# A change to a kernel

A Trainium2 kernel in Tile. Each change is traced through the code before it is run; then its result is given, and at the end why.

## The inputs

From the reference program:

~~~python
D_MODEL = 1024
BATCH = 1
SEQ = 2048
DEPTH = 1
GDN_HEADS = 8
GDN_HEAD_DIM = 128
GDN_WIDTH = GDN_HEADS * GDN_HEAD_DIM
GDN_CONV = 4
CHUNK = 64
CONV_WIDTH = 1024
SHORT_CONV = 3
MIX_WIDTH = GDN_WIDTH + CONV_WIDTH
EPS = 1e-6
PROJ_SPLITS = (
    3 * GDN_WIDTH,
    GDN_WIDTH,
    GDN_HEADS,
    GDN_HEADS,
    CONV_WIDTH,
    CONV_WIDTH,
    CONV_WIDTH,
    CONV_WIDTH,
)
PROJ_WIDTH = sum(PROJ_SPLITS)
kernel_name = "hybrid_gdn_shortconv_block"
_drawn_inputs = setup_inputs
def setup_inputs(seed: int = 0) -> dict:
    key = jax.random.key(seed)
    ks = jax.random.split(key, 12)
    f32 = jnp.float32
    x = jax.random.normal(ks[0], (BATCH, SEQ, D_MODEL), f32)
    norm_in_w = 1.0 + 0.02 * jax.random.normal(ks[1], (DEPTH, D_MODEL), f32)
    w_in = jax.random.normal(ks[2], (DEPTH, D_MODEL, PROJ_WIDTH), f32) * D_MODEL ** -0.5
    conv_qkv_w = jax.random.normal(ks[3], (DEPTH, GDN_CONV, 3 * GDN_WIDTH), f32) * GDN_CONV ** -0.5
    A_log = jnp.log(jax.random.uniform(ks[4], (DEPTH, GDN_HEADS), f32, minval=1.0, maxval=16.0))
    dt = jnp.exp(jax.random.uniform(ks[5], (DEPTH, GDN_HEADS), f32,
                                    minval=math.log(1e-3), maxval=math.log(1e-1)))
    dt_bias = dt + jnp.log(-jnp.expm1(-dt))
    gdn_norm_w = 1.0 + 0.02 * jax.random.normal(ks[6], (DEPTH, GDN_HEAD_DIM), f32)
    conv_w = jax.random.normal(ks[7], (DEPTH, SHORT_CONV, CONV_WIDTH), f32) * SHORT_CONV ** -0.5
    conv_b = 0.01 * jax.random.normal(ks[8], (DEPTH, CONV_WIDTH), f32)
    w_out = jax.random.normal(ks[9], (DEPTH, MIX_WIDTH, D_MODEL), f32) * MIX_WIDTH ** -0.5
    final_norm_w = 1.0 + 0.02 * jax.random.normal(ks[10], (D_MODEL,), f32)
    return {"x": x, "norm_in_w": norm_in_w, "w_in": w_in, "conv_qkv_w": conv_qkv_w,
            "A_log": A_log, "dt_bias": dt_bias, "gdn_norm_w": gdn_norm_w,
            "conv_w": conv_w, "conv_b": conv_b, "w_out": w_out,
            "final_norm_w": final_norm_w}
def setup_inputs(seed=0):
    import zlib
    import numpy as np
    out = dict(_drawn_inputs(seed))
    spreads = {}
    factors = {'norm_in_w': 2.811, 'gdn_norm_w': 7.763, 'conv_b': 8.0, 'final_norm_w': 2.923}
    for name, (base, spread) in spreads.items():
        noise = np.random.default_rng([zlib.crc32(name.encode()), seed]).standard_normal(out[name].shape)
        drawn = base * np.exp(spread * noise) if base else spread * noise
        out[name] = jnp.asarray(drawn.astype(out[name].dtype))
    for name, factor in factors.items():
        out[name] = (out[name] * factor).astype(out[name].dtype)
    return out
~~~

## The kernel

This version passes the check below.

~~~python
import math
from contextlib import ExitStack
import concourse.bass as bass
import concourse.tile as tile
from concourse import mybir
from concourse.masks import make_identity
from concourse._compat import with_exitstack
F32 = mybir.dt.float32
F32R = mybir.dt.float32r
F16 = mybir.dt.float16
I32 = mybir.dt.int32
AF = mybir.ActivationFunctionType
ALU = mybir.AluOpType
P = 128
EPS = 1e-6
NT4 = 6
SHIFT = (0, 3, 5)
PACE = 1.75
XL = (3, 3)
PAIR = (1,0)
END = (0,1)
WS = 4
NG = (2, 2)
TG = 2
WBEG = 2
PSUM = bass.MemoryType.PSUM
DRAM = bass.MemoryType.DRAM
@with_exitstack
def hybrid_layer_kernel(ctx, tc, x, norm_in_w, w_in, conv_qkv_w, A_log, dt_bias, gdn_norm_w,
                        conv_w, conv_b, w_out, final_norm_w, out):
    nc = tc.nc
    PE, ACT, DVE, POOL, SP = nc.tensor, nc.scalar, nc.vector, nc.gpsimd, nc.sync
    T, D = x.shape[-2], x.shape[-1]
    H = A_log.shape[-1]
    G = conv_b.shape[-1] // P
    KD = D // P
    HALF = T // 2
    BLK = min(512, HALF)
    NB = HALF // BLK
    NC = HALF // P
    CB = BLK // P
    KM = H + G
    NW = min(512, D)
    NN = D // NW
    R = H * NC
    xf = x[0]
    w_in, w_out = w_in[0], w_out[0]
    outf = out[0]
    w_in_v = w_in.rearrange("(k p) n -> p k n", p=P)
    w_out_v = w_out.rearrange("(k p) n -> p k n", p=P)
    colq, colk, colv, colz = 0, H * P, 2 * H * P, 3 * H * P
    colba = 4 * H * P
    colb = colba + 2 * H
    colc = colb + G * P
    colh = colc + G * P
    colzc = colh + G * P
    const = ctx.enter_context(tc.tile_pool(name="const", bufs=1))
    dram = ctx.enter_context(tc.tile_pool(name="dram", bufs=1, space=DRAM))
    psd = ctx.enter_context(tc.tile_pool(name="psd", bufs=2, space=PSUM))
    pst = ctx.enter_context(tc.tile_pool(name="pst", bufs=2, space=PSUM))
    psr = ctx.enter_context(tc.tile_pool(name="psr", bufs=2, space=PSUM))
    pso = ctx.enter_context(tc.tile_pool(name="pso", bufs=2, space=PSUM))
    def ps_dense():
        return psd.tile([P, 512], F32, tag="d", name="ps_d")
    def ps_t():
        return pst.tile([P, 512], F32, tag="t", name="ps_t")
    def ps_o():
        return pso.tile([P, 512], F32, tag="o", name="ps_o")
    def ps_r():
        return psr.tile([P, 512], F32, tag="r", name="ps_r")
    mixd = dram.tile([T // P, P, KM, P], F32, name="mixd")
    hp = ctx.enter_context(tc.tile_pool(name="hp", bufs=1))
    wst = ctx.enter_context(tc.tile_pool(name="wst", bufs=2))
    sm = ctx.enter_context(tc.tile_pool(name="sm", bufs=2))
    tp = ctx.enter_context(tc.tile_pool(name="tp", bufs=NT4))
    hd = ctx.enter_context(tc.tile_pool(name="hd", bufs=1))
    once = hd.tile([P, NC, P], F32, tag="vp", name="once")
    rows_a, rows_b, mid = once[:, 0, :], once[:, 1, :], once[:, 2, :]
    xt0 = []
    for i in range(0, CB, 2):
        x2 = hd.tile([P, 2, NC * P], F32, tag=("kq", "NA")[i // 2], name="x2", bufs=2)
        xt0 += [x2[:, 0, 0:D], x2[:, 1, 0:D]]
    raw0 = wst.tile([P, KD, P], F32, tag="wr", name="raw")
    nexpA = const.tile([P, H], F32, name="nexpA")
    dtb = const.tile([P, H], F32, name="dtb")
    n1, n2, n3 = 4 * 3 * H, 3 * G, G
    for i in range(CB):
        SP.dma_start(xt0[i], xf[i * P:(i + 1) * P, :])
        if i == 0:
            SP.dma_start(rows_b[0:KD, :], norm_in_w[0].rearrange("(t c) -> t c", c=P))
            SP.dma_start(rows_b[KD:KD + 1, :], gdn_norm_w)
    SP.dma_start(raw0, w_in_v[:, :, colk:colk + P])
    ident = const.tile([P, P], F32, name="ident")
    make_identity(nc, ident)
    ones = const.tile([P, P], F32, name="ones")
    POOL.memset(ones, 1.0)
    incl = const.tile([P, P], F32, name="incl")
    POOL.affine_select(out=incl, in_=ones, pattern=[[1, P]], compare_op=ALU.is_ge, fill=0.0,
                       base=0, channel_multiplier=-1)
    after = const.tile([P, P], F32, name="after")
    POOL.affine_select(out=after, in_=ones, pattern=[[-1, P]], compare_op=ALU.is_ge, fill=0.0,
                       base=-1, channel_multiplier=1)
    POOL.affine_select(out=mid, in_=ones, pattern=[[0, P]], compare_op=ALU.is_ge, fill=0.0,
                       base=P // 2 - 1, channel_multiplier=-1)
    cent = const.tile([P, P], F32, name="cent")
    DVE.tensor_tensor(cent, incl, mid, op=ALU.subtract)
    half_pow = const.tile([P, max(NC, 8)], F32, name="half_pow")
    POOL.memset(half_pow, 0.5)
    nhalf_pow = const.tile([P, max(NC, 8)], F32, name="nhalf_pow")
    POOL.memset(nhalf_pow, -0.5)
    cols_a = const.tile([P, P], F32, name="cols_a")
    cols_b = const.tile([P, KD + 1], F32, name="cols_b")
    pw = ps_t()
    PE.transpose(pw[:, 0:KD + 1], rows_b[0:KD + 1, :], ident[0:KD + 1, 0:KD + 1])
    DVE.tensor_copy(cols_b, pw[:, 0:KD + 1])
    expo = const.tile([P, 1], F32, name="expo")
    POOL.memset(expo, float("inf"))
    def pow2_below(out, sq, gain):
        r = sm.tile([P, 1], F32, tag="p2", name="p2")
        DVE.tensor_scalar(r, sq, 1e-30, None, op0=ALU.max)
        POOL.tensor_tensor(r, r, nhalf_pow[:, 0:1], op=ALU.pow)
        DVE.tensor_tensor(r.bitcast(I32), r.bitcast(I32), expo.bitcast(I32), op=ALU.bitwise_and)
        DVE.tensor_scalar(out, r, gain, None, op0=ALU.mult)
    cols_x = const.tile([P, KD], F32, name="cols_x")
    sx = const.tile([P, 1], F32, name="sx")
    isx = const.tile([P, 1], F32, name="isx")
    def scale_x():
        m = sm.tile([P, KD], F32, tag="m8", name="m8", bufs=1)
        DVE.tensor_tensor(m, cols_b[:, 0:KD], cols_b[:, 0:KD], op=ALU.mult)
        m1 = sm.tile([P, 1], F32, tag="m1", name="m1", bufs=1)
        DVE.tensor_reduce(m1, m, axis=mybir.AxisListType.X, op=ALU.max)
        pt = ps_t()
        PE.transpose(pt[0:1, 0:P], m1, ident)
        m2 = sm.tile([1, 1], F32, tag="m2", name="m2", bufs=1)
        DVE.tensor_reduce(m2, pt[0:1, 0:P], axis=mybir.AxisListType.X, op=ALU.max)
        pt = ps_t()
        PE.matmul(pt[:, 0:1], ones[0:1, :], m2, start=True, stop=True)
        pow2_below(sx, pt[:, 0:1], 256.0)
        DVE.reciprocal(isx, sx)
        DVE.tensor_scalar(cols_x, cols_b[:, 0:KD], sx, None, op0=ALU.mult)
    scale_x()
    def load_rows():
        SP.dma_start(nexpA, A_log.to_broadcast([P, H]))
        SP.dma_start(dtb, dt_bias.to_broadcast([P, H]))
        SP.dma_start(rows_a[0:n1, :], conv_qkv_w[0].rearrange("j (t c) -> (j t) c", c=P))
        SP.dma_start(rows_a[n1:n1 + n2, :], conv_w[0].rearrange("j (t c) -> (j t) c", c=P))
        SP.dma_start(rows_a[n1 + n2:n1 + n2 + n3, :], conv_b[0].rearrange("(t c) -> t c", c=P))
    def use_rows():
        n = n1 + n2 + n3
        pw = ps_t()
        PE.transpose(pw[:, 0:n], rows_a[0:n, :], ident[0:n, 0:n])
        DVE.tensor_copy(cols_a[:, 0:n], pw[:, 0:n])
        ACT.activation(nexpA, nexpA, AF.Exp)
        DVE.tensor_scalar(nexpA, nexpA, -1.0, None, op0=ALU.mult)
    def wq(j, t):
        i = j * 3 * H + t
        return cols_a[:, i:i + 1]
    def wc(j, t):
        i = n1 + j * G + t
        return cols_a[:, i:i + 1]
    def bc(t):
        i = n1 + n2 + t
        return cols_a[:, i:i + 1]
    gnw = cols_b[:, KD:KD + 1]
    fold = const.tile([P, P], F32, name="fold")
    DVE.tensor_tensor(fold[:, 0:32], ident[:, 0:32], ident[:, 32:64], op=ALU.add)
    DVE.tensor_tensor(fold[:, 0:32], fold[:, 0:32], ident[:, 64:96], op=ALU.add)
    DVE.tensor_tensor(fold[:, 0:32], fold[:, 0:32], ident[:, 96:128], op=ALU.add)
    for a in range(1, 4):
        DVE.tensor_copy(fold[:, a * 32:(a + 1) * 32], fold[:, 0:32])
    S_all = const.tile([P, H, P], F32, name="S_all")
    Wt = [const.tile([P, NC, P], F32, name=f"Wt{i}") for i in range(2)]
    for w in Wt:
        POOL.memset(w, 0.0)
    Vt = const.tile([P, NC, 64], F32, name="Vt")
    POOL.memset(Vt, 0.0)
    halo = const.tile([P, 3 * H, 3], F32, name="halo")
    POOL.memset(halo, 0.0)
    halo_c = const.tile([P, G, 2], F32, name="halo_c")
    POOL.memset(halo_c, 0.0)
    tasks = []
    clock = [0]
    done = set()
    def spawn(gen, wait=0):
        tasks.append([clock[0] + wait, gen])
    def slot():
        clock[0] += 1
        for t in list(tasks):
            if t[0] <= clock[0]:
                try:
                    t[0] = clock[0] + next(t[1])
                except StopIteration:
                    tasks.remove(t)
    def need(*keys):
        while not all(k in done for k in keys):
            yield 1
    held = []
    def hold():
        while held:
            yield 1
        held.append(1)
    live = [0]
    def room(n=1):
        while live[0] + n > NT4:
            yield 1
    def free4(n=1):
        live[0] -= n
    def t4(name):
        while live[0] >= NT4:
            slot()
        live[0] += 1
        return tp.tile([P, HALF + 3], F32, tag="t4", name=name)
    def sumsq(acc, src):
        junk = sm.tile([P, P], mybir.dt.bfloat16, tag="junk", name="junk")
        ACT.activation(junk, src, AF.Square, accum_out=acc)
    xs_all = [({}, {}), ({}, {})]
    def load_x(half, b):
        xt = []
        t0 = half * HALF + b * BLK
        if half == 0 and b == 0:
            xts[half, b] = xt0
            return
        if b == 0:
            for i in range(0, CB, 2):
                x2 = hd.tile([P, 2, NC * P], F32, tag=("kq", "NA")[i // 2], name="x2", bufs=2)
                xt += [x2[:, 0, 0:D], x2[:, 1, 0:D]]
            for i in range(CB):
                SP.dma_start(xt[i], xf[t0 + i * P:t0 + (i + 1) * P, :])
        else:
            for i in range(CB):
                yield from room()
                xt.append(t4("xx")[:, 0:D])
                SP.dma_start(xt[i], xf[t0 + i * P:t0 + (i + 1) * P, :])
        xts[half, b] = xt
    def norm_x(half, b):
        for xx in xts[half, b]:
            s2 = sm.tile([P, 2], F32, tag="s2", name="s2", bufs=4)
            nj = (D + 511) // 512
            if half == 0:
                junk = hd.tile([P, NC * P], F32, tag="E", name="junk")
                ACT.activation(junk[:, 0:D], xx, AF.Square, accum_out=s2[:, 0:1])
                nj = 0
            for j in range(nj):
                w = min(512, D - j * 512)
                junk = ps_t()
                ACT.activation(junk[:, 0:w], xx[:, j * 512:j * 512 + w], AF.Square,
                               accum_out=s2[:, j:j + 1])
            if half:
                yield NG[0]
            ss = s2[:, 0:1]
            if nj == 2:
                DVE.tensor_tensor(ss, ss, s2[:, 1:2], op=ALU.add)
            DVE.tensor_scalar(ss, ss, 1.0 / D, EPS, op0=ALU.mult, op1=ALU.add)
            rs = sm.tile([P, 1], F32, tag="rs", name="rs", bufs=4)
            POOL.tensor_tensor(rs, ss, nhalf_pow[:, 0:1], op=ALU.pow)
            if half:
                yield NG[1]
            DVE.tensor_scalar(xx, xx, rs, None, op0=ALU.mult)
    def put_x(half, b, k, pt):
        xh, xl = xs_all[half]
        hx = hp.tile([P, 2, BLK], F16, tag=f"x{k}_{b}", name="hx")
        hh, hl = hx[:, 0], hx[:, 1]
        ACT.activation(hh, pt[:, 0:BLK], AF.Copy, scale=cols_x[:, k:k + 1])
        DVE.scalar_tensor_tensor(hl, pt[:, 0:BLK], cols_x[:, k:k + 1], hh,
                                 op0=ALU.mult, op1=ALU.subtract)
        xh[k, b], xl[k, b] = hh, hl
    def trans_x(half, b):
        xt = xts.pop((half, b))
        for k in range(KD):
            pt = ps_t()
            for i in range(CB):
                PE.transpose(pt[:, i * P:(i + 1) * P], xt[i][:, k * P:(k + 1) * P], ident)
            put_x(half, b, k, pt)
            if k % TG == TG - 1:
                yield 1
        if b:
            free4(CB)
        done.add(("x", half, b))
    xts = {}
    def prep_x(half, b):
        if half and b == 0:
            yield from need(("rec", half * H - 2))
        yield from load_x(half, b)
        yield 2
        if half == 0:
            yield from need(("x", half, b - 1))
            yield 1
        yield from norm_x(half, b)
        if half == 0:
            yield 17
        else:
            if b:
                yield from need(("x", half, b - 1))
            yield from need(("free", half - 1, b))
        yield from trans_x(half, b)
    def first_x():
        for _ in load_x(0, 0):
            pass
        fetch(0)
        fetch(1)
        fetch(2)
        for i in range(2):
            for _ in norm_w(i):
                pass
        load_rows()
        pts = [(ps_dense, ps_t, ps_r, ps_o)[k // 2]() for k in range(KD)]
        for _ in norm_x(0, 0):
            pass
        for i, xx in enumerate(xts.pop((0, 0))):
            for k in range(KD):
                PE.transpose(pts[k][:, i * P:(i + 1) * P], xx[:, k * P:(k + 1) * P], ident)
        for _ in split(0):
            pass
        for k in range(KD):
            put_x(0, 0, k, pts[k])
        done.add(("x", 0, 0))
    raws, splits, scales = {}, {}, {}
    nscale = (4 * H + 4 * G) + 1
    wscale = const.tile([P, nscale, 2], F32, name="wscale")
    def norm_w(i):
        if i < len(cols) and cols[i][0] not in scales:
            n = len(scales)
            s_, inv = wscale[:, n, 0:1], wscale[:, n, 1:2]
            scales[cols[i][0]] = s_, inv
            ss = sm.tile([P, 1], F32, tag="wss", name="wss")
            junk = hp.tile([P, KD * P], mybir.dt.bfloat16, tag="r7", name="junk")
            ACT.activation(junk, raws[i].rearrange("p k c -> p (k c)"), AF.Square, accum_out=ss)
            yield 1
            pt = ps_t()
            PE.matmul(pt[:, 0:1], ones, ss, start=True, stop=True)
            pow2_below(s_, pt[:, 0:1], 8192.0)
            yield 1
            DVE.reciprocal(inv, s_)
            DVE.tensor_tensor(inv, inv, isx, op=ALU.mult)
    def fetch(i):
        if i < len(cols):
            col, ba = cols[i]
            if i == 0:
                raws[i] = raw0
                return
            raw = (hp.tile([P, KD, P], F32, tag="r0", name="raw") if i % 3 == 2 else
                   wst.tile([P, KD, P], F32, tag="wr", name="raw"))
            if ba:
                SP.dma_start(raw[:, :, 0:2 * H], w_in_v[:, :, colba:colba + 2 * H])
                POOL.memset(raw[:, :, 2 * H:P], 0.0)
            else:
                SP.dma_start(raw, w_in_v[:, :, col:col + P])
            raws[i] = raw
    def split(i):
        if i < len(cols):
            raw, (col, ba) = raws.pop(i), cols[i]
            s_ = scales[col][0]
            wh = wst.tile([P, KD, P], F16, tag="wl" if ba else "wh", name="wh")
            ACT.activation(wh, raw, AF.Copy, scale=s_)
            yield 1
            if i and cols[i - 1][1]:
                yield from need(("ba", i - 1))
            if ba:
                DVE.scalar_tensor_tensor(wh[:, :, 2 * H:4 * H], raw[:, :, 0:2 * H], s_,
                                         wh[:, :, 0:2 * H], op0=ALU.mult, op1=ALU.subtract)
                wl = None
            else:
                wl = wst.tile([P, KD, P], F16, tag="wl", name="wl")
                DVE.scalar_tensor_tensor(wl, raw, s_, wh, op0=ALU.mult, op1=ALU.subtract)
            splits[i] = (wh, wl, scales[col][1])
    cur = [0]
    def next_split():
        spawn(split(cur[0]), 1)
    def next_w(ahead=True):
        i = cur[0]
        cur[0] += 1
        while i not in splits:
            slot()
        w = splits.pop(i)
        fetch(i + 3)
        spawn(norm_w(i + 2), 2)
        if ahead:
            next_split()
        if i == len(cols) - 1:
            spawn(out_start())
        for b in range(NB):
            if i == ncol0 - XL[b]:
                spawn(prep_x(1, b))
        return w
    def dense(w, b, half):
        xh, xl = xs_all[half]
        wh, wl, inv = w
        while (0, b) not in xh:
            slot()
        ps = ps_dense()
        mm = []
        fr = not END[half] and (cur[0] == len(cols) or (half == 0 and cur[0] == ncol0))
        for k in range(KD):
            mm += [(wh, k, xh), (wh, k, xl)] + ([(wl, k, xh)] if wl is not None else [])
        for n, (w_, k, x_) in enumerate(mm):
            while (k, b) not in xh:
                slot()
            PE.matmul(ps[:, 0:BLK], w_[:, k, :], x_[k, b], start=n == 0, stop=n == len(mm) - 1)
            if n % 8 == 7 and n + 1 < len(mm):
                slot()
        if fr:
            done.add(("free", half, b))
        return ps[:, 0:BLK], inv
    def gates_block(half, w, b, rows):
        ps, inv = dense(w, b, half)
        ACT.activation(rows[0:4 * H, b * BLK:(b + 1) * BLK], ps[0:4 * H, :], AF.Copy, scale=inv[0:4 * H])
        slot()
    def gates_post(half, rows):
        pt = ps_t()
        for c in range(NC):
            PE.transpose(pt[:, c * 4 * H:(c + 1) * 4 * H], rows[0:4 * H, c * P:(c + 1) * P],
                         ident[0:4 * H, 0:4 * H])
        free4()
        ptv = pt[:, 0:NC * 4 * H].rearrange("p (c j) -> p c j", j=4 * H)
        lo = sm.tile([P, NC, 2 * H], F32, tag="lo", name="lo", bufs=1)
        DVE.tensor_copy(lo, ptv[:, :, 2 * H:4 * H])
        def small(name, bufs=1):
            return sm.tile([P, H, NC], F32, tag=name, name=name, bufs=bufs)
        tmp = sm.tile([P, 2 * H, NC], F32, tag="batmp", name="batmp", bufs=1)
        DVE.tensor_tensor(tmp.rearrange("p h c -> p c h"), ptv[:, :, 0:2 * H], lo, op=ALU.add)
        yield 1
        y = small("y")
        DVE.tensor_tensor(y, tmp[:, H:2 * H, :], dtb.unsqueeze(2).to_broadcast([P, H, NC]),
                          op=ALU.add)
        ab = small("ab")
        DVE.scalar_tensor_tensor(ab, y, -1.0, y, op0=ALU.mult, op1=ALU.max)
        beta = small("beta", 2)
        ACT.activation(beta, tmp[:, 0:H, :], AF.Exp, scale=-1.0)
        e = small("e")
        ACT.activation(e, ab, AF.Exp, scale=-1.0)
        yield 1
        DVE.tensor_scalar(ab, e, 2.0, None, op0=ALU.add)
        DVE.reciprocal(ab, ab)
        s = small("s")
        DVE.tensor_tensor(s, e, ab, op=ALU.mult)
        z = small("e")
        DVE.tensor_tensor(z, s, s, op=ALU.mult)
        p = small("poly")
        DVE.tensor_scalar(p, z, 1.0 / 15, 1.0 / 13, op0=ALU.mult, op1=ALU.add)
        yield 1
        for d in (11, 9, 7, 5, 3, 1):
            DVE.tensor_tensor(p, p, z, op=ALU.mult)
            DVE.tensor_scalar(p, p, 1.0 / d, None, op0=ALU.add)
        yield 1
        DVE.scalar_tensor_tensor(p, s, 2.0, p, op0=ALU.mult, op1=ALU.mult)
        DVE.scalar_tensor_tensor(p, y, 0.0, p, op0=ALU.max, op1=ALU.add)
        g = small("g")
        DVE.tensor_tensor(g, p, nexpA.unsqueeze(2).to_broadcast([P, H, NC]), op=ALU.mult)
        DVE.tensor_scalar(beta, beta, 1.0, None, op0=ALU.add)
        DVE.reciprocal(beta, beta)
        yield 1
        gv = g.rearrange("p h c -> p (h c)")
        yield from hold()
        pg = ps_t()
        for i, m in enumerate((incl, after, ones, cent)):
            PE.matmul(pg[:, i * R:(i + 1) * R], m, gv, start=True, stop=True)
        pr = pg[:, 4 * R:4 * R + 2 * P]
        PE.matmul(pr[0:R, 0:P], gv, cent, start=True, stop=True)
        PE.matmul(pr[0:R, P:2 * P], gv, incl, start=True, stop=True)
        yield 1
        dec = sm.tile([P, 3, H, NC], F32, tag="dec", name="dec")
        ACT.activation(dec.rearrange("p a h c -> p (a h c)"), pg[:, 0:3 * R], AF.Exp)
        ngc = small("ngc", 2)
        DVE.tensor_scalar(ngc.rearrange("p h c -> p (h c)"), pg[:, 3 * R:4 * R], -1.0, None,
                          op0=ALU.mult)
        grow = sm.tile([R, 2, P], F32, tag="grow", name="grow", bufs=1)
        DVE.tensor_copy(grow[:, 0, :], pr[0:R, 0:P])
        ACT.activation(grow[:, 1, :], pr[0:R, P:2 * P], AF.Exp)
        held.clear()
        yield 1
        gd = dram.tile([2, H, NC, P], F32, tag=f"gd{half}", name="gd")
        SP.dma_start(gd.rearrange("a h c i -> (h c) a i"), grow)
        gts[half] = (beta, dec, ngc, gd)
        done.add(("g", half))
    gts = {}
    def conv_post(half, h, t, raw, which, st):
        if half == 0:
            DVE.tensor_copy(halo[:, t, :], raw[:, HALF:HALF + 3])
        yield from room()
        acc = t4("cacc")[:, 0:HALF]
        DVE.tensor_scalar(acc, raw[:, 3:3 + HALF], wq(3, t), None, op0=ALU.mult)
        yield 1
        for j in (2, 1, 0):
            DVE.scalar_tensor_tensor(acc, raw[:, j:j + HALF], wq(j, t), acc,
                                     op0=ALU.mult, op1=ALU.add)
            if j == 0:
                free4()
            yield 1
        if which != "v":
            free4()
        if which == "v":
            ACT.activation(acc, acc, AF.Silu)
            st["v"] = acc
        else:
            ACT.activation(st["kq"][:, :, 0 if which == "k" else 1, :],
                           acc.rearrange("p (c i) -> p c i", i=P), AF.Silu)
        done.add((which, half, h))
    def conv_evac(half, t, raw, b, ps):
        if b == 0:
            raw[0] = t4("craw")
            if half == 0:
                DVE.memset(raw[0][:, 0:3], 0.0)
            else:
                DVE.tensor_copy(raw[0][:, 0:3], halo[:, t, :])
        ps, inv = ps
        ACT.activation(raw[0][:, 3 + b * BLK:3 + (b + 1) * BLK], ps, AF.Copy, scale=inv)
        slot()
    def conv_heads(half, h, whiches, st):
        ts = [{"k": H + h, "q": h, "v": 2 * H + h}[w] for w in whiches]
        raws_ = [[None] for _ in whiches]
        ws = [next_w(i == 0) for i in range(len(whiches))]
        for b in range(NB):
            for i, which in enumerate(whiches):
                ps = dense(ws[i], b, half)
                if i == 0 and b == NB - 1:
                    next_split()
                conv_evac(half, ts[i], raws_[i], b, ps)
                if b == NB - 1:
                    spawn(conv_post(half, h, ts[i], raws_[i][0], which, st), 0)
    def gates(half):
        wg = next_w()
        ig = cur[0] - 1
        rows = t4("rows")
        for b in range(NB):
            gates_block(half, wg, b, rows)
        done.add(("ba", ig))
        spawn(gates_post(half, rows), 1)
    def conv_head(half, h, which, st):
        t = {"k": H + h, "q": h, "v": 2 * H + h}[which]
        w = next_w()
        raw = [None]
        if which == "k" and h == 0:
            wg = next_w()
            ig = cur[0] - 1
        for b in range(NB):
            if which == "k" and h == 0 and b:
                gates_block(half, wg, b, rows)
                if b == NB - 1:
                    done.add(("ba", ig))
                    spawn(gates_post(half, rows), 1)
            conv_evac(half, t, raw, b, dense(w, b, half))
            if which == "k" and h == 0 and b == 0:
                rows = t4("rows")
                gates_block(half, wg, b, rows)
        spawn(conv_post(half, h, t, raw[0], which, st), 0)
    def wait_for(*keys):
        while not all(k in done for k in keys):
            slot()
    def head(half, h):
        idx = half * H + h
        if idx >= 2:
            wait_for(("rec", idx - 2))
        st = sts[h] = {"kq": hd.tile([P, NC, 2, P], F32, tag="kq", name="kq", bufs=2)}
        if h == 0 and PAIR[half]:
            conv_heads(half, h, "kq", st)
            gates(half)
        else:
            conv_head(half, h, "k", st)
        spawn(gdn(half, h, st), 1)
    def qvhead(half, h):
        if h or not PAIR[half]:
            conv_head(half, h, "q", sts[h])
        conv_head(half, h, "v", sts[h])
    def zhead(half, h, st):
        idx = half * H + h
        if idx:
            wait_for(*[("on", idx - 1, b) for b in range(NB)], ("mix", idx - 1))
        zs = hd.tile([P, HALF], F32, tag="zs", name="zs")
        w = next_w()
        for b in range(NB):
            ps, inv = dense(w, b, half)
            ACT.activation(zs[:, b * BLK:(b + 1) * BLK], ps, AF.Silu, scale=inv)
            slot()
        st["z"] = zs
        done.add(("z", half, h))
    def gdn(half, h, st):
        idx = half * H + h
        yield from need(("g", half))
        if idx:
            yield from need(("na", idx - 1))
        kq = st["kq"]
        beta, dec, ngc, gd = gts[half]
        E = hd.tile([P, NC, P], F32, tag="E", name="E")
        SP.dma_start(E, gd[0, h:h + 1].to_broadcast([P, NC, P]))
        yield 2
        POOL.affine_select(out=E, in_=E, pattern=[[0, NC], [1, P]], compare_op=ALU.is_ge,
                           fill=-1e30, base=0, channel_multiplier=-1)
        yield from need(("k", half, h))
        yield 1
        kss = sm.tile([P, NC], F32, tag="kss", name="kss")
        qss = sm.tile([P, 4 * NC], F32, tag="qss", name="qss")
        kst = hd.tile([P, NC, P], F32, tag="kst", name="kst", bufs=2)
        cj = sm.tile([P, NC], F32, tag="cj", name="cj")
        ce = sm.tile([P, NC], F32, tag="ce", name="ce")
        rn = sm.tile([P, NC], F32, tag="rn", name="rn")
        for b in range(NB):
            sl = slice(b * CB, (b + 1) * CB)
            yield from hold()
            pk = ps_t()
            for i in range(CB):
                PE.transpose(pk[:, i * P:(i + 1) * P], kq[:, b * CB + i, 0, :], ident)
            for i in range(CB):
                c = b * CB + i
                sumsq(kss[:, c:c + 1], pk[:, i * P:(i + 1) * P])
            yield 1
            DVE.tensor_scalar(rn[:, sl], kss[:, sl], EPS, None, op0=ALU.add)
            DVE.reciprocal(cj[:, sl], rn[:, sl])
            DVE.tensor_tensor(cj[:, sl], cj[:, sl], beta[:, h, sl], op=ALU.mult)
            DVE.tensor_tensor(ce[:, sl], cj[:, sl], dec[:, 1, h, sl], op=ALU.mult)
            DVE.tensor_tensor(kst[:, sl, :], pk[:, 0:BLK].rearrange("p (c i) -> p c i", i=P),
                              ce[:, sl].unsqueeze(2).to_broadcast([P, CB, P]), op=ALU.mult)
            held.clear()
            yield 2
        for c in range(NC):
            ACT.activation(E[:, c, :], E[:, c, :], AF.Exp, bias=ngc[:, h, c:c + 1])
            if c % 4 == 3:
                yield 1
        POOL.tensor_tensor(rn, rn, half_pow[:, 0:NC], op=ALU.pow)
        yield from need(("q", half, h))
        yield 1
        NA = hd.tile([P, NC, 2, P], F32, tag="NA", name="NA", bufs=2)
        for c0 in range(0, NC, 2):
            pq = ps_t()
            for i in range(2):
                c = c0 + i
                PE.matmul(pq[:, i * 256:(i + 1) * 256], kq[:, c, 0, :],
                          kq[:, c].rearrange("p a i -> p (a i)"), start=True, stop=True)
            for i in range(2):
                c = c0 + i
                DVE.scalar_tensor_tensor(
                    NA[:, c], pq[:, i * 256:(i + 1) * 256].rearrange("p (a i) -> p a i", a=2),
                    cj[:, c:c + 1], E[:, c, :].unsqueeze(1).to_broadcast([P, 2, P]),
                    op0=ALU.mult, op1=ALU.mult)
            yield 1
        done.add(("na", idx))
        if idx:
            yield from need(("w", idx - 1))
        nd = dram.tile([4, NC, 32, 32], F32, tag="nd", name="nd", bufs=2)
        for a in range(4):
            r0 = a * 32
            SP.dma_start(nd[a].rearrange("c r x -> r c x"), NA[r0:r0 + 32, :, 0, r0:r0 + 32])
        yield 1
        npart = 4 * NC
        nb = hd.tile([npart, 32, 32], F32, tag="nb", name="nb")
        SP.dma_start(nb.rearrange("p r x -> p (r x)"), nd.rearrange("a c r x -> (a c) (r x)"))
        W = Wt[idx % 2]
        spawn(invert(nb, W, ("w", idx)), WBEG)
        if idx:
            yield from need(("rec", idx - 1))
        qs = hd.tile([P, NC, P], F32, tag="qs", name="qs")
        SP.dma_start(qs, gd[1, h:h + 1].to_broadcast([P, NC, P]))
        vp = hd.tile([P, NC, P], F32, tag="vp", name="vp")
        DVE.transpose(vp, kq[:, :, 1, :])
        ACT.activation(vp, vp, AF.Square)
        yield 1
        DVE.tensor_reduce(qss, vp.rearrange("p c (a i) -> p (c a) i", i=32), axis=mybir.AxisListType.X, op=ALU.add)
        yield from need(("v", half, h))
        yield 2
        vT = st["v"]
        for b in range(NB):
            sl = slice(b * CB, (b + 1) * CB)
            pv = ps_t()
            for i in range(CB):
                c = b * CB + i
                PE.transpose(pv[:, i * P:(i + 1) * P], vT[:, c * P:(c + 1) * P], ident)
            DVE.tensor_tensor(vp[:, sl, :], pv[:, 0:BLK].rearrange("p (c i) -> p c i", i=P),
                              rn[:, sl].unsqueeze(2).to_broadcast([P, CB, P]), op=ALU.mult)
            yield 1
        free4()
        DVE.tensor_tensor(qs, qs, kq[:, :, 1, :], op=ALU.mult)
        yield from need(("w", idx))
        V = Vt
        for a, q0 in ((0, 0), (2, 0), (1, 32)):
            r0 = a * 32
            DVE.transpose(V[r0:r0 + 32, :, q0:q0 + 32], W[r0:r0 + 32, :, r0:r0 + 32])
        yield 1
        Q = hd.tile([P, NC, 64], F32, tag="Q", name="Q")
        N1 = NC * 32
        pqs = {}
        for a in (0, 2):
            p0, p1 = a * 32, a * 32 + 32
            pq = pqs[a] = ps_t()
            for c in range(NC):
                PE.matmul(pq[p1:p1 + 32, c * 32:(c + 1) * 32], NA[p0:p0 + 32, c, 0, p1:p1 + 32],
                          V[p0:p0 + 32, c, 0:32], start=True, stop=True)
            ACT.activation(Q[p1:p1 + 32, :, 0:32],
                           pq[p1:p1 + 32, 0:N1].rearrange("p (c i) -> p c i", i=32), AF.Copy)
        yield 1
        for a in (0, 2):
            p0, p1 = a * 32, a * 32 + 32
            pq = ps_t()
            for c in range(NC):
                PE.matmul(pq[p0:p0 + 32, c * 32:(c + 1) * 32], Q[p1:p1 + 32, c, 0:32],
                          W[p1:p1 + 32, c, p1:p1 + 32], start=True, stop=True)
                if a == 0:
                    PE.matmul(pq[p1:p1 + 32, c * 32:(c + 1) * 32], W[p1:p1 + 32, c, p1:p1 + 32],
                              Q[p1:p1 + 32, c, 0:32], start=True, stop=True)
            DVE.tensor_copy(W[p0:p0 + 32, :, p1:p1 + 32],
                            pq[p0:p0 + 32, 0:N1].rearrange("p (c i) -> p c i", i=32))
            if a == 0:
                ACT.activation(V[p1:p1 + 32, :, 0:32],
                               pq[p1:p1 + 32, 0:N1].rearrange("p (c i) -> p c i", i=32), AF.Copy)
        yield 1
        pq = ps_t()
        for c in range(NC):
            PE.matmul(pq[64:128, c * 64:(c + 1) * 64], NA[0:64, c, 0, 64:128], V[0:64, c, :],
                      start=True, stop=True)
        ACT.activation(Q[64:128], pq[64:128, 0:NC * 64].rearrange("p (c i) -> p c i", i=64), AF.Copy)
        yield 1
        pq = ps_t()
        for c in range(NC):
            PE.matmul(pq[0:64, c * 64:(c + 1) * 64], Q[64:128, c, :], W[64:128, c, 64:128],
                      start=True, stop=True)
        DVE.tensor_copy(W[0:64, :, 64:128], pq[0:64, 0:NC * 64].rearrange("p (c i) -> p c i", i=64))
        yield 1
        S = S_all[:, h, :]
        for b in range(NB):
            po = pso.tile([P, CB, P], F32, tag="o", name="po")
            for i in range(CB):
                c = b * CB + i
                first = half == 0 and c == 0
                r = sm.tile([P, P], F32, tag="r", name="r")
                if first:
                    DVE.tensor_scalar(r, vp[:, c, :], -1.0, None, op0=ALU.mult)
                else:
                    pa = ps_r()
                    PE.matmul(pa[:, 0:P], kq[:, c, 0, :], S, start=True, stop=True)
                    DVE.scalar_tensor_tensor(r, pa[:, 0:P], dec[:, 0, h, c:c + 1], vp[:, c, :],
                                             op0=ALU.mult, op1=ALU.subtract)
                    PE.matmul(po[:, i, :], S, qs[:, c, :], start=True, stop=False)
                yield 1
                pu = ps_r()
                PE.matmul(pu[:, 0:P], W[:, c, :], r, start=True, stop=True)
                u = sm.tile([P, P], F32, tag="u", name="u")
                ACT.activation(u, pu[:, 0:P], AF.Copy)
                yield 1
                pe = ps_r()
                PE.matmul(pe[:, 0:P], kst[:, c, :], u, start=True, stop=True)
                if first:
                    DVE.tensor_copy(S, pe[:, 0:P])
                else:
                    DVE.scalar_tensor_tensor(S, S, dec[:, 2, h, c:c + 1], pe[:, 0:P],
                                             op0=ALU.mult, op1=ALU.add)
                PE.matmul(po[:, i, :], u, NA[:, c, 1, :], start=first, stop=True)
                yield 1
            if b == NB - 1:
                done.add(("rec", idx))
            spawn(gdn_post(half, h, b, po, qss, st), 1)
    def gdn_post(half, h, b, po, qss, st):
        idx = half * H + h
        nq = CB * 4
        sl = slice(b * nq, (b + 1) * nq)
        osq = hd.tile([P, nq, 32], F32, tag="osq", name="osq")
        on = hd.tile([P, nq, 32], F32, tag="on", name="on")
        pov = po.rearrange("p c (a i) -> p (c a) i", i=32)
        ACT.activation(osq, pov, AF.Square)
        yield 2
        DVE.transpose(on, osq)
        op = sm.tile([P, nq], F32, tag="op", name="op")
        DVE.tensor_reduce(op, on, axis=mybir.AxisListType.X, op=ALU.add)
        DVE.scalar_tensor_tensor(op, qss[:, sl], EPS * P * P, op, op0=ALU.mult, op1=ALU.add)
        yield 2
        pt = ps_t()
        PE.matmul(pt[:, 0:nq], fold, op, start=True, stop=True)
        oss = sm.tile([P, nq], F32, tag="oss", name="oss")
        DVE.tensor_scalar(oss, pt[:, 0:nq], 1.0 / P, EPS * EPS * P, op0=ALU.mult, op1=ALU.add)
        POOL.tensor_tensor(oss, oss, nhalf_pow[:, 0:1].to_broadcast([P, nq]), op=ALU.pow)
        yield 7
        DVE.transpose(osq, oss.unsqueeze(2).to_broadcast([P, nq, 32]))
        DVE.tensor_tensor(on, pov, osq, op=ALU.mult)
        done.add(("on", idx, b))
        yield from need(("z", half, h))
        yield 2
        zs = st["z"]
        zb = zs[:, b * BLK:(b + 1) * BLK]
        DVE.scalar_tensor_tensor(zb, on.rearrange("p a i -> p (a i)"), gnw, zb, op0=ALU.mult, op1=ALU.mult)
        yield 2
        t0 = half * NC + b * CB
        SP.dma_start(mixd[t0:t0 + CB, :, h, :].rearrange("t p i -> p t i"),
                     zb.rearrange("p (t i) -> p t i", i=P))
        if b == NB - 1:
            done.add(("mix", idx))
    def invert(nb, W, key):
        npart = 4 * NC
        tmp = hd.tile([npart, 16 * 16], F32, tag="nbt", name="nbt")
        cost = 0.0
        for m in range(30, 0, -1):
            n = 31 - m
            tv = tmp[:, 0:m * n].rearrange("p (r x) -> p r x", x=n)
            POOL.tensor_tensor(tv, nb[:, 0:m, m:m + 1].to_broadcast([npart, m, n]),
                               nb[:, m:m + 1, m + 1:32].to_broadcast([npart, m, n]), op=ALU.mult)
            POOL.tensor_tensor(nb[:, 0:m, m + 1:32], nb[:, 0:m, m + 1:32], tv, op=ALU.subtract)
            cost += 5.0e-3 * m * n + 0.2
            if cost > PACE:
                cost -= PACE
                yield 1
        POOL.memset(nb.rearrange("p r x -> p (r x)")[:, 0:1024:33], -1.0)
        wd = dram.tile([4, NC, 32, 32], F32, tag="wd", name="wd", bufs=2)
        yield 2
        SP.dma_start(wd.rearrange("a c r x -> (a c) (r x)"), nb.rearrange("p r x -> p (r x)"))
        yield 1
        for a in range(4):
            r0 = a * 32
            SP.dma_start(W[r0:r0 + 32, :, r0:r0 + 32], wd[a].rearrange("c r x -> r c x"))
        yield 3
        done.add(key)
    cst = {}
    def conv_a(half, g):
        cs = t4("cs")
        w = next_w()
        for b in range(NB):
            ps, inv = dense(w, b, half)
            ACT.activation(cs[:, b * BLK:(b + 1) * BLK], ps, AF.Copy, scale=inv)
            slot()
        w = next_w()
        pp = t4("pp")
        if half == 0:
            DVE.memset(pp[:, 0:2], 0.0)
        else:
            DVE.tensor_copy(pp[:, 0:2], halo_c[:, g, :])
        for b in range(NB):
            ps, inv = dense(w, b, half)
            DVE.scalar_tensor_tensor(pp[:, 2 + b * BLK:2 + (b + 1) * BLK], ps, inv,
                                     cs[:, b * BLK:(b + 1) * BLK], op0=ALU.mult, op1=ALU.mult)
            slot()
        y = cst[g] = t4("yy")[:, 0:HALF]
        def taps():
            if half == 0:
                DVE.tensor_copy(halo_c[:, g, :], pp[:, HALF:HALF + 2])
            DVE.tensor_scalar(y, pp[:, 2:2 + HALF], wc(2, g), bc(g), op0=ALU.mult, op1=ALU.add)
            for j in (1, 0):
                yield 1
                DVE.scalar_tensor_tensor(y, pp[:, j:j + HALF], wc(j, g), y,
                                         op0=ALU.mult, op1=ALU.add)
            free4(2)
            done.add(("y", half, g))
        spawn(taps())
    def conv_b_(half, g, last):
        y = cst[g]
        def gate(b, ps):
            while ("y", half, g) not in done:
                slot()
            ps, inv = ps
            DVE.scalar_tensor_tensor(y[:, b * BLK:(b + 1) * BLK], ps, inv,
                                     y[:, b * BLK:(b + 1) * BLK], op0=ALU.mult, op1=ALU.mult)
            slot()
        def silu(b, ps):
            ps, inv = ps
            ACT.activation(zc[:, b * BLK:(b + 1) * BLK], ps, AF.Silu, scale=inv)
            slot()
        if last:
            zc = t4("zc")[:, 0:HALF]
        w = next_w()
        if last:
            w2 = next_w(False)
            for b in range(NB):
                ps = dense(w, b, half)
                if b == NB - 1:
                    next_split()
                gate(b, ps)
                ps = dense(w2, b, half)
                done.add(("free", half, b))
                silu(b, ps)
        else:
            for b in range(NB):
                gate(b, dense(w, b, half))
            w = next_w()
            zc = t4("zc")[:, 0:HALF]
            for b in range(NB):
                silu(b, dense(w, b, half))
        def fin():
            DVE.tensor_tensor(y, y, zc, op=ALU.mult)
            yield 9
            SP.dma_start(mixd[half * NC:(half + 1) * NC, :, H + g, :].rearrange("t p i -> p t i"),
                         y.rearrange("p (t i) -> p t i", i=P))
            free4(2)
        spawn(fin())
    NT = T // P
    KH = KM // 2
    NPR = NT // 2
    hptag = [(f"r{i}",) for i in range(1, 8)]
    hptag += [(f"x{k}_{b}", f"x{k + 1}_{b}") for b in range(NB) for k in range(0, KD, 2)] + [("r0",)]
    assert NW <= BLK and KM <= len(hptag) and KM <= 2 * NC and KM % 2 == 0 and NT % 2 == 0
    wtile, wraw, mixs, mraw, part = {}, {}, {}, {}, {}
    stat = const.tile([P, NN, NT], F32, name="stat")
    wseq = [(n, k) for n in range(NN) for k in range(0, KM, 2)]
    jobs = [(n, t) for n in range(NN) for t in range(NT)]
    resbuf = {}
    def load_wo(i):
        if i < len(wseq):
            n, k = wseq[i]
            if i % 4 < 2:
                raw = wst.tile([P, KD, P], F32, tag="wr", name="wor").rearrange("p k c -> p (k c)")
            else:
                raw = wst.tile([P, KD, P], F32, tag="wh", name="wor").rearrange("p k c -> p (k c)")
            raw = raw[:, 0:2 * NW].rearrange("p (k c) -> p k c", k=2)
            SP.dma_start(raw, w_out_v[:, k:k + 2, n * NW:(n + 1) * NW])
            wraw[i] = raw
    wi = [0, 0]
    def split_wo():
        i, s_ = divmod(wi[0], 2)
        wi[0] += 1
        n, k = wseq[i]
        k += s_
        raw = wraw[i][:, s_, :]
        if len(hptag[k]) == 1:
            ab = hp.tile([P, 2, NW], F32R, tag=hptag[k][0], name="wo")
            a, b = ab[:, 0], ab[:, 1]
        else:
            a, b = [hp.tile([P, NW], F32R, tag=t, name="wo1") for t in hptag[k]]
        ACT.activation(a, raw, AF.Copy)
        DVE.tensor_tensor(b, raw, a, op=ALU.subtract)
        wtile[n, k] = (a, b)
        if s_ == 1:
            load_wo(i + 4)
    def load_mix(j, h):
        if j < len(jobs):
            yield from room()
            mr = t4("mr")[:, 0:KH * P].rearrange("p (k i) -> p k i", i=P)
            SP.dma_start(mr, mixd[jobs[j][1], :, h * KH:(h + 1) * KH, :])
            mraw[j, h] = mr
    def split_mix(j, h):
        if j < len(jobs):
            mm = hd.tile([P, 2, KH, P], F32R, tag=("kq", "NA")[h], name="mm", bufs=2)
            mr = mraw.pop((j, h))
            ACT.activation(mm[:, 0], mr, AF.Copy)
            yield 1
            DVE.tensor_tensor(mm[:, 1], mr, mm[:, 0], op=ALU.subtract)
            free4()
            mixs[j, h] = mm
            yield from load_mix(j + 2, h)
    def load_res(j):
        if j < len(jobs):
            n, t = jobs[j]
            if n < NN - 1:
                key = t // 2
                if key not in resbuf:
                    tg = ("E", "qs", "vp", "kst", "kst", "zs", "wl", "wl")[key]
                    if tg == "zs":
                        rt = hd.tile([P, HALF], F32, tag="zs", name="res")
                    elif tg == "wl":
                        rt = wst.tile([P, KD, P], F32, tag=tg, name="res")
                        rt = rt.rearrange("p a b -> p (a b)")
                    else:
                        rt = hd.tile([P, NC, P], F32, tag=tg, name="res", bufs=2 if tg == "kst" else 1)
                        rt = rt.rearrange("p a b -> p (a b)")
                    resbuf[key] = rt
                xx = resbuf[key][:, (t % 2) * NW:(t % 2 + 1) * NW]
            else:
                xx = hd.tile([P, NW], F32, tag=("on", "Q", "nb")[t % 3], name="xo")
            SP.dma_start(xx, xf[t * P:(t + 1) * P, n * NW:(n + 1) * NW])
            part[t, n] = xx
    def finish(j, ps):
        n, t = jobs[j]
        xx = part[t, n]
        DVE.tensor_tensor(xx, ps, xx, op=ALU.add)
        yield 1
        junk = ps_t()[:, 0:NW]
        ACT.activation(junk, xx, AF.Square, accum_out=stat[:, n, t:t + 1])
        if n < NN - 1:
            load_res(j + 2)
            return
        yield 1
        ss = stat[:, 0, t:t + 1]
        for m in range(1, NN):
            DVE.tensor_tensor(ss, ss, stat[:, m, t:t + 1], op=ALU.add)
        DVE.tensor_scalar(ss, ss, 1.0 / D, EPS, op0=ALU.mult, op1=ALU.add)
        POOL.tensor_tensor(ss, ss, nhalf_pow[:, 0:1], op=ALU.pow)
        yield 1
        for m in range(NN):
            xx = part[t, m]
            DVE.scalar_tensor_tensor(xx, xx, ss, fnw[:, m * NW:(m + 1) * NW],
                                     op0=ALU.mult, op1=ALU.mult)
            SP.dma_start(outf[t * P:(t + 1) * P, m * NW:(m + 1) * NW], xx)
        load_res(j + 2)
    def mix1():
        yield from split_mix(0, 1)
        yield from split_mix(1, 1)
    def out_start():
        load_wo(0)
        load_wo(1)
        yield from load_mix(0, 0)
        yield from load_mix(1, 0)
        yield from load_mix(0, 1)
        yield from load_mix(1, 1)
        yield 2
        yield from need(("rec", 2 * H - 2))
        yield from split_mix(0, 0)
        yield from need(("free", 1, 0), ("rec", 2 * H - 1))
        yield from split_mix(1, 0)
        for i in range(WS):
            split_wo()
            yield 1
        done.add("mix0")
    plan = []
    for half in range(2):
        convs = [(f, half, g) for g in range(G) for f in ("ca", "cb")]
        for i in range(H):
            plan.append(("k", half, i))
            plan.append(("qv", half, i))
            if i:
                plan.append(("z", half, i - 1))
            n = 1 if (half == 1 and i in SHIFT) or (half == 0 and i == H - 1 and END[0]) else 2
            plan += convs[:n]
            convs = convs[n:]
        if END[half]:
            plan += convs[:-1]
            plan.append(("z", half, H - 1))
            plan += convs[-1:]
        else:
            plan.append(("z", half, H - 1))
            plan += convs
    cols = []
    for kind, half, i in plan:
        if kind == "k":
            cols.append((colk + i * P, False))
            if i == 0:
                cols += [(colq, False), (colba, True)] if PAIR[half] else [(colba, True)]
        elif kind == "qv":
            cols += [(c + i * P, False) for c in ((colq, colv) if i or not PAIR[half] else (colv,))]
        elif kind == "z":
            cols.append((colz + i * P, False))
        elif kind == "ca":
            cols += [(c + i * P, False) for c in (colc, colh)]
        elif kind == "cb":
            cols += [(c + i * P, False) for c in (colb, colzc)]
        if half == 0:
            ncol0 = len(cols)
    first_x()
    spawn(prep_x(0, 1))
    slot()
    def rows_task():
        yield 2
        use_rows()
    spawn(rows_task())
    sts = {}
    for n, (kind, half, i) in enumerate(plan):
        if kind == "k":
            head(half, i)
        elif kind == "qv":
            qvhead(half, i)
        elif kind == "z":
            zhead(half, i, sts[i])
        elif kind == "ca":
            conv_a(half, i)
        elif kind == "cb":
            conv_b_(half, i, END[half] and (n + 1 == len(plan) or plan[n + 1][1] != half))
    wait_for("mix0")
    load_wo(2)
    load_wo(3)
    load_res(0)
    load_res(1)
    for pr in range(len(jobs) // 2):
        j0, j1 = 2 * pr, 2 * pr + 1
        n = jobs[j0][0]
        if pr == 1:
            fnw = t4("fnw")[:, 0:D]
            SP.dma_start(fnw, final_norm_w.rearrange("(a d) -> a d", a=1).to_broadcast([P, D]))
        pool = (ps_dense, ps_r)[pr % 2]
        pss = [pool()[:, 0:NW], pool()[:, 0:NW]]
        last = pr % NPR == NPR - 1
        for k in range(KM):
            while (n, k) not in wtile or (pr % NPR == 0 and n == 0 and k + 2 < KM and (n, k + 2) not in wtile):
                split_wo()
            h, kk = divmod(k, KH)
            while (j0, h) not in mixs or (j1, h) not in mixs:
                slot()
            def mm3(j, ps, k):
                mm = mixs[j, k // KH]
                kk = k % KH
                wh, wl = wtile[n, k]
                PE.matmul(ps, mm[:, 0, kk, :], wh, start=k == 0, stop=False)
                PE.matmul(ps, mm[:, 0, kk, :], wl, start=False, stop=False)
                PE.matmul(ps, mm[:, 1, kk, :], wh, start=False, stop=k == KM - 1)
            mm3(j0, pss[0], k)
            if pr < len(jobs) // 2 - 1:
                mm3(j1, pss[1], k)
            if last and n < NN - 1:
                split_wo()
            if k == 1:
                if pr == 0:
                    spawn(mix1())
                else:
                    spawn(split_mix(j0, 1), 1)
                    spawn(split_mix(j1, 1), 2)
            if k == KH + 1:
                spawn(split_mix(j0 + 2, 0), 1)
                spawn(split_mix(j1 + 2, 0), 2)
            slot()
        spawn(finish(j0, pss[0]), 1)
        if pr == len(jobs) // 2 - 1:
            for k in range(KM):
                mm3(j1, pss[1], k)
                slot()
        spawn(finish(j1, pss[1]), 2)
    while tasks:
        slot()
    keep_order(tc)
def keep_order(tc):
    last = {}
    dep = mybir.DependencyInfo(mybir.DependencyClass.NoSync, mybir.DependencyReason.DATA)
    E = mybir.EngineType
    for i in list(tc.nc.cur_bb.bb.instructions):
        if i.engine in (E.PE, E.Activation, E.DVE, E.Pool, E.SP):
            if i.engine in last:
                tc.add_manual_dep(i, last[i.engine].name, dep, reason="order")
            last[i.engine] = i
_INS = ["x", "norm_in_w", "w_in", "conv_qkv_w", "A_log", "dt_bias", "gdn_norm_w", "conv_w", "conv_b",
        "w_out", "final_norm_w"]
def kernel(**inputs):
    import numpy as _np
    import concourse.bacc as _bacc
    import concourse.tile as _tile
    from concourse import mybir as _mybir
    from concourse.bass_utils import run_bass_kernel_spmd as _run
    nc = _bacc.Bacc("TRN2", target_bir_lowering=False, num_devices=1)
    arrays, args = {}, []
    for name in _INS:
        a = _np.ascontiguousarray(inputs[name])
        arrays[f"in_{name}_dram"] = a
        args.append(nc.dram_tensor(f"in_{name}_dram", a.shape, _mybir.dt.from_np(a.dtype),
                                   kind="ExternalInput").ap())
    shape = inputs["x"].shape
    args.append(nc.dram_tensor("out_0_dram", shape, _mybir.dt.from_np(_np.dtype("float32")),
                               kind="ExternalOutput").ap())
    with _tile.TileContext(nc) as tc:
        hybrid_layer_kernel(tc, *args)
    r = _run(nc, [arrays], core_ids=[0])
    return r.results[0]["out_0_dram"]
~~~

## The check

Each version is built for the chip and then run in the instruction-level simulator with its race detector on. The run must end, and the outputs must be finite and agree with the reference within bounds. A version can fail by a data race, a semaphore race, a deadlock, NaN or inf, wrong values, a read of memory that it has not written, or a refusal by the build. The simulator fills memory that was never written with NaN and refuses most reads of bytes that still belong to an earlier tile. Tile gives a tile its slot at its first write; tiles of one tag take their slots in the order in which the code first writes them, while other ready work may be reordered; a deadlock over slots is found when the kernel is built. The race detector takes semaphore waits and drains, with what follows from them, as order. Queue order serves between TensorE's matmuls and transposes, except in the row-tile case below; on another engine it does not order a compute instruction's write after an earlier compute instruction's read, whatever the distance. It also counts as data races, when nothing orders them, two engines on one PSUM bank and 32-partition quadrant, reads included; two matmuls from different row tiles of one tiling mode into one bank and quadrant; and two Pool instructions in which different Q7 cores both read or both write the same 16 partitions, the cores being counted from each operand's start partition. A wait on an engine's compute instruction covers its earlier compute instructions. Most reads of SBUF or PSUM bytes last written under another tensor's name are refused, padding included.

## Change 1, to the kernel above

~~~diff
--- before.py
+++ after.py
@@ -299,9 +299,6 @@
         fetch(0)
         fetch(1)
         fetch(2)
-        for i in range(2):
-            for _ in norm_w(i):
-                pass
         load_rows()
         pts = [(ps_dense, ps_t, ps_r, ps_o)[k // 2]() for k in range(KD)]
         for _ in norm_x(0, 0):
@@ -309,11 +306,21 @@
         for i, xx in enumerate(xts.pop((0, 0))):
             for k in range(KD):
                 PE.transpose(pts[k][:, i * P:(i + 1) * P], xx[:, k * P:(k + 1) * P], ident)
+        nw = norm_w(0)
+        next(nw)
+        for k in (2, 3):
+            put_x(0, 0, k, pts[k])
+        next(nw)
+        for k in (0, 1):
+            put_x(0, 0, k, pts[k])
+        for _ in nw:
+            pass
         for _ in split(0):
             pass
-        for k in range(KD):
+        for k in range(4, KD):
             put_x(0, 0, k, pts[k])
         done.add(("x", 0, 0))
+        spawn(norm_w(1))
     raws, splits, scales = {}, {}, {}
     nscale = (4 * H + 4 * G) + 1
     wscale = const.tile([P, nscale, 2], F32, name="wscale")
@@ -332,6 +339,7 @@
             yield 1
             DVE.reciprocal(inv, s_)
             DVE.tensor_tensor(inv, inv, isx, op=ALU.mult)
+            done.add(("scale", cols[i][0]))
     def fetch(i):
         if i < len(cols):
             col, ba = cols[i]
@@ -348,6 +356,7 @@
             raws[i] = raw
     def split(i):
         if i < len(cols):
+            yield from need(("scale", cols[i][0]))
             raw, (col, ba) = raws.pop(i), cols[i]
             s_ = scales[col][0]
             wh = wst.tile([P, KD, P], F16, tag="wl" if ba else "wh", name="wh")
~~~

### Trace

1. The diff, hunk by hunk.
- `first_x`, removed: the loop that drove `norm_w(0)` and `norm_w(1)` to the end before `load_rows()`. It touches `wscale` columns 0 and 1, tags "wss", "p2", "r7" and PSUM tag "t".
- `first_x`, added: after the transposes, `norm_w(0)` is stepped by hand around `put_x` for k = 2, 3, then 0, 1. Then come `split(0)`, `put_x` for 4 to 7, and `spawn(norm_w(1))`.
- `norm_w`, added: `done.add(("scale", cols[i][0]))` at the end.
- `split`, added: `yield from need(("scale", cols[i][0]))` at the head.

2. PSUM in `first_x`. `pts` takes k = 0,1 from `ps_dense`, 2,3 from `ps_t`, 4,5 from `ps_r` and 6,7 from `ps_o`, two bufs each, so all 8 banks are in use. `norm_w(0)` calls `ps_t()` in its second segment, a third tile of tag "t". Can its slot be freed before its matmul is issued? It takes the slot of `pts[2]`, whose release follows all its accessors: the four transposes, then the ACT and DVE reads in `put_x(0, 0, 2, ...)`. The first `next(nw)` stops after the Square, which takes no PSUM. `put_x` for 2 and 3 is then emitted, and only the second `next(nw)` emits `PE.matmul(pt[:, 0:1], ones, ss, ...)`. No later instruction is needed for the release.

3. Could engine order, pinned by `keep_order`, close a cycle around that matmul?
- PE: 32 transposes, then the matmul.
- ACT: squares of x, Square of `raws[0]`, Copy k=2, Copy k=3, Copy 0, Copy 1, Copy into `wh`, then 4 to 7.
- DVE: row scaling of x, `hl` 2, `hl` 3, the max on `pt`, the bit-and, the mult into `s_`, `hl` 0, `hl` 1, the reciprocal, `inv`, `wl`, then the rest.
- POOL: the `pow` for x, then the one for `p2`.

The matmul waits on ACT Copy 2 and DVE `hl` 2, and both depend only on transposes already ahead in PE. The Square needs only the DMA of `raw0`, which SP issued before anything here. No cycle forms.

4. Bank conflicts. The new matmul writes the bank last read by ACT and DVE in `put_x` 2. The slot release makes it wait for both. DVE reads `pt[:, 0:1]` after the matmul by a data dependency. The matmul uses `start=True`, which by the Trainium skill's PSUM page clears the bits of the bank over the quadrants written and overwrites, so bits left by the transposes do not matter. Only column 0 is read, and that is the column written. The next "t" tile takes the `pts[3]` slot, also fully read in emitted code.

5. Generator arithmetic. `norm_w(0)` has two yields when the column is not in `scales`, and `scales` is empty at that point. `next` twice consumes both; the `for` runs `DVE.reciprocal(inv, s_)`, the multiply by `isx`, and the `done.add`. `isx` was written in `scale_x()`. `split(0)` then finds ("scale", colk) in `done`, so its `need` yields nothing. It reads `s_`, written by `pow2_below`. This order is sound, and the names `done`, `need` and `cols` exist before `first_x()` is called.

6. `put_x` order. Each k has its own tag `x{k}_0`, and `xh[k, 0]` is keyed by k, so the order 2, 3, 0, 1, 4..7 changes no slot sharing. All eight are in place before `done.add(("x", 0, 0))`. `cols_x` was written in `scale_x()`.

7. Is `s_` for column 1 written before `split(1)` reads it? `cols` begins k, q, ba (True), v. `spawn(norm_w(1))` is at clock 0, ahead of `prep_x(0, 1)`.
- Clock 1: segment one, the Square of `raws[1]`, with `n = len(scales)` = 1. `fetch(1)` filled that raw.
- `next_w` for i = 0: pops split 0, `fetch(3)`, spawns `norm_w(2)` for clock 3 and `split(1)` for clock 2.
- Clock 2: segment two of `norm_w(1)` writes `s_`. `split(1)` finds no key and yields 1.
- Clock 3: `norm_w(1)` stands earlier in `tasks`, finishes and adds the key. `split(1)` goes on.
- Clock 4: `wl` is emitted and `splits[1]` is set.

`next_w` for i = 1 meanwhile runs `slot()`, one more turn than before. It terminates.

8. Does `raws.pop(1)` come before `norm_w(1)` reads `raws[1]`? The pop now stands after the `need`, hence after the last segment. `fetch(3)` takes the `raw0` slot of "wr", whose readers (Square, `wh` Copy, `wl`) are emitted. `fetch(4)` runs in `next_w` i = 1, after `splits[1]` exists, so the readers of `raws[1]` are emitted too. The SP order cannot lock.

9. Middle and last trips: can a `need` stay unmet? Keys are columns. Every first-half i ≥ 2 gets `spawn(norm_w(i + 2), 2)` from `next_w`, and 0 and 1 are handled by `first_x`. `norm_w` itself never waits on a key. For i = 2, the key is colba; `split(2)` is spawned from `next_split()` in `conv_heads` after the last-block dense of k, many slots past clock 5. In the second half `norm_w` does nothing, but each column was keyed in the first half: PAIR only reorders q and ba. At the end, i + 2 beyond `len(cols)` does nothing, and `split` guards with `if i < len(cols)` before the `need`. No task hangs.

10. Small tags. "wss" has two bufs: `norm_w(1)` uses its `ss` at clock 2, and `norm_w(2)` first writes at clock 3. "p2" is used up inside a segment. "r7" has one buf, and its junk is only written; the next Square waits for its release. That junk has no later reader. "wl" for ba takes the slot of `wl` 0, whose matmuls are already emitted by `dense(ws[0], 1, half)`.

11. Timing of neighbours. `use_rows()` still runs at clock 4, and `prep_x(0, 1)` keeps clocks 1, 3, 4, 21. `conv_post` comes after a full dense pass, so `cols_a` is written first. `load_rows()` writes `rows_a`, a region that `norm_w` never touched; the removed loop carried no wait it needs. No new tile adds space, and no operand kind is new.

12. Weighing. No step left a fault. The riskiest new access is the `norm_w(0)` matmul into a "t" slot while all eight banks hold `pts`. The `for k in (2, 3): put_x(0, 0, k, pts[k])` before the second `next(nw)` closes it. The next riskiest is the late `norm_w(1)`, closed by the `need` on ("scale", ...). The values computed are the same as before, so the forecast is a pass.

Verdict before the run: it passes the check (chance of passing: 95 in 100).

### Result

The version passed the check.

## Why change 1 passed

A near version deadlocked:

~~~text
DeadlockException: Deadlock detected!
Tile ps_t_247 (needed by I-248, InstMatmult from kernel.py::330) is waiting for a slot of tag 't' of pool 'pst' (bufs=2); all of that tag's slots are held by ps_t_178, ps_t_179.
Tile raw_296 (needed by I-297, InstDMACopy from kernel.py::348) is waiting for a slot of tag 'wr' of pool 'wst' (bufs=2); all of that tag's slots are held by raw_166, raw_91.
If the tiles on a line above must be live at the same time, raise bufs= for their tag or give some of them another tag.
  line 1128, in kernel: with _tile.TileContext(nc) as tc:
~~~

From that version to this one:

~~~diff
--- before.py
+++ after.py
@@ -307,9 +307,16 @@
             for k in range(KD):
                 PE.transpose(pts[k][:, i * P:(i + 1) * P], xx[:, k * P:(k + 1) * P], ident)
-        for _ in norm_w(0):
+        nw = norm_w(0)
+        next(nw)
+        for k in (2, 3):
+            put_x(0, 0, k, pts[k])
+        next(nw)
+        for k in (0, 1):
+            put_x(0, 0, k, pts[k])
+        for _ in nw:
             pass
         for _ in split(0):
             pass
-        for k in range(KD):
+        for k in range(4, KD):
             put_x(0, 0, k, pts[k])
         done.add(("x", 0, 0))
~~~

The riskiest place is the matmul inside `norm_w(0)`, issued while `pts` fills all eight PSUM banks. Its `ps_t()` tile is the third of a tag with two slots. It can be placed only after every reader of `pts[2]`. Here `for k in (2, 3): put_x(0, 0, k, pts[k])` stands before the second `next(nw)`, so the ACT and DVE reads of that slot precede everything that needs `s_`.

In the near version `norm_w(0)` ran to its end before any `put_x`. ps_t_247 waited for a slot held by ps_t_178 and ps_t_179, the two `ps_t` tiles of `pts`. Their ACT reads stood behind `ACT.activation(wh, raw, AF.Copy, scale=s_)` in the order that `keep_order` fixes. That copy needs `s_`, which comes from the blocked matmul, so the cycle closes. The message gives the slot rule and the holders; the ACT link is read from the code.

The second line of the message, raw_296, is likely `fetch(3)` waiting for the slot of `raw0`, whose `split(0)` readers are stuck behind the same cycle.

The original kernel was safe because it ran `norm_w(0)` and `norm_w(1)` before `pts` existed. The deferred `norm_w(1)` is covered by the `need` on `("scale", cols[i][0])` before `raws.pop(i)`.

On a chip. No chip run of this version is shown, and a pass in the simulator leaves that open.

The trace in hindsight. The forecast was right. Steps 2 and 3 decided it: the slot of `pts[2]` has its readers ahead of the matmul, and no engine order closes a cycle.

Step 3 is false where it says Copy 2 and `hl` 2 "depend only on transposes already ahead in PE". Both also read `cols_x`, `hl` 2 reads `hh`, and ACT order puts the Square of `raws[0]`, with its DMA, before Copy 2. The matmul itself also needs `ss` from that Square. All of these are issued earlier, so the conclusion holds.

The clock counts of steps 7 and 11 recount correctly. The pass settles, in the build and the simulator, the doubts about the slot, the bank and the late `norm_w(1)`. No step rested on left-out lines.

To carry over. When a helper that takes a PSUM tile is moved to a point where all slots of its tag are live, check that every reader of the slot it will take is issued before anything, on any engine kept in order, that needs the helper's result.
